# A change to a kernel

A Trainium2 kernel in Tile. Each change is traced through the code before it is run; then its result is given, and at the end why.

## The inputs

From the reference program:

~~~python
D_MODEL = 1024
BATCH = 1
SEQ = 256
DEPTH = 2
EPS = 1e-6
GLA_HEADS = 4
GLA_DK = 128
GLA_DV = 256
GLA_GATE_RANK = 16
GLA_GATE_TAU = 16.0
GLA_CHUNK = 64
GLA_PROJ = GLA_HEADS * (2 * GLA_DK + 2 * GLA_DV) + GLA_GATE_RANK
SWA_HEADS = 16
SWA_KV_HEADS = 4
SWA_GROUP = SWA_HEADS // SWA_KV_HEADS
SWA_HEAD_DIM = 64
SWA_WINDOW = 128
SWA_BLOCK = 128
ROT_DIM = SWA_HEAD_DIM // 4
ROPE_THETA = 500000.0
PEER_HEADS = 8
PEER_N_KEYS = 128
PEER_EXPERTS = PEER_N_KEYS * PEER_N_KEYS
PEER_TOPK = 16
PEER_QDIM = 256
PEER_BLOCK = 128
CHUNK = 64
Q_BLOCK = 128
D_FF = 4 * D_MODEL
A_HEADS = 4
A_DQK = 128
A_DV = D_MODEL // A_HEADS
B_HEADS = 8
B_NOPE = 128
B_ROPE = 64
B_VDIM = D_MODEL // B_HEADS
B_QLORA = 384
B_KVLORA = 256
ROPE_THETA_2 = 10000.0
N_A = DEPTH // 2
N_B = DEPTH - N_A
A_PROJ = A_HEADS * (2 * A_DQK + A_DV) + D_MODEL + 2 * A_HEADS
_drawn_inputs = setup_inputs
def setup_inputs(seed=0):
    out = dict(first_inputs(seed))
    for name, value in second_inputs(seed + 1).items():
        if name != "x":
            out[name + "_2"] = value
    return out
def setup_inputs(seed=0):
    import zlib
    import numpy as np
    out = dict(_drawn_inputs(seed))
    spreads = {}
    factors = {'norm_g': 3.314,
     'gla_b_g2': 4.359,
     'gla_norm_g': 7.062,
     'kv_mod_b': 6.407,
     'kv_norm_g': 8.0,
     'swa_sinks': 8.0,
     'mod_b_2': 2.682,
     'norm_g_2': 3.094,
     'a_head_norm_2': 8.0,
     'b_q_norm_2': 8.0,
     'kv_mod_b_2': 8.0,
     'kv_norm_2': 8.0,
     'kv_lora_norm_2': 8.0}
    for name, (base, spread) in spreads.items():
        noise = np.random.default_rng([zlib.crc32(name.encode()), seed]).standard_normal(out[name].shape)
        drawn = base * np.exp(spread * noise) if base else spread * noise
        out[name] = __import__('jax').numpy.asarray(drawn.astype(out[name].dtype))
    for name, factor in factors.items():
        out[name] = (out[name] * factor).astype(out[name].dtype)
    return out
~~~

## The kernel

This version passes the check below. Parts that the changes do not touch are left out, as marked.

~~~python
from collections import deque
from contextlib import ExitStack
import numpy as np
import concourse.bass as bass
import concourse.tile as tile
from concourse import act_sets, mybir
from concourse._compat import with_exitstack
F32 = mybir.dt.float32
F32R = mybir.dt.float32r
I32 = mybir.dt.int32
U32 = mybir.dt.uint32
AF = mybir.ActivationFunctionType
ALU = mybir.AluOpType
X = mybir.AxisListType.X
PSUM = bass.MemoryType.PSUM
TABLES = {n: i for i, n in enumerate(act_sets.set_names())}
T = 256
D = 1024
KD = D // 128
# ... lines 20 to 42 left out
def _constants():
# ... lines 44 to 48 left out
    def rot(head, half):
# ... lines 50 to 55 left out
    out["rot1"] = rot(64, 8)
    out["rot2"] = rot(64, 32)
    out["cmask"] = (p[:, None] <= f[None, :]) & (p[:, None] // 64 == f[None, :] // 64)
    swa = np.full((128, 384), NEG)
# ... lines 60 to 71 left out
    out["sel"] = sel.reshape(128, 512)
# ... lines 73 to 85 left out
def _om(w):
    k, n = w.shape
    w = w.reshape(k // 128, 128, n // 128, 128)
    return [w[:, :, j].transpose(1, 0, 2).reshape(128, k) for j in range(n // 128)]
def _kom(w):
    k, n = w.shape
    b = w.reshape(k // 128, 128, n // 128, 128).transpose(1, 0, 2, 3).reshape(128, -1)
    return [b[:, i:i + 1024] for i in range(0, b.shape[1], 1024)]
def _km(w):
    return [w[k:k + 128] for k in range(0, w.shape[0], 128)]
def _pad(w, n):
    return np.concatenate([w, np.zeros((w.shape[0], n - w.shape[1]), w.dtype)], 1)
def _weight_chunks(a):
    c = []
    def zipped(*lists):
        return [x for group in zip(*lists) for x in group]
    w = a["gla_w_in"][0]
    c += zipped(_km(w[:, 2048:3072]), _km(w[:, 1024:2048]))
    c += _om(_pad(w[:, 3072:3088], 128))
# ... lines 105 to 111 stand in the diff
        r += [v[:, j] for j in range(128)]
# ... lines 113 to 138 stand in the diff
    c += _km(w[:, 1024:2048])
    c += _om(np.repeat(w[:, 3072:3080], 32, axis=1))
    c += zipped(_om(w[:, 512:1024]), _om(w[:, :512]))
    og = w[:, 2048:3072].reshape(4, 2, 128, 2, 512).transpose(3, 0, 2, 1, 4)
    c += [og[e, i].reshape(128, 1024) for e in range(2) for i in range(4)]
    c += _km(a["a_w_out_2"][0])
    c += ffn(0)
    wd = a["w_dkv_2"]
    c += _kom(np.concatenate([wd, wd[:, 256:320]], 1))
    c += _kom(a["b_w_qa_2"][0])
    wu = a["w_ukv_2"].reshape(256, 8, 256)
    kn = _om(wu[:, :, :128].reshape(256, 1024))
    c += [np.concatenate(kn[4 * i:4 * i + 4], 1) for i in range(2)]
    c += _km(wu[:, :, 128:].reshape(256, 1024))
    wb = a["b_w_qb_2"][0].reshape(384, 8, 192)
    for j in range(4):
        rope = np.concatenate([wb[:, 2 * j, 128:], wb[:, 2 * j + 1, 128:]], 1)
        c.append(np.concatenate(_om(rope) + _om(wb[:, 2 * j, :128]), 1))
        c += _om(wb[:, 2 * j + 1, :128])
# ... lines 158 to 173 left out
def _mods(base, parts):
    for q in parts:
        MOD_ORDER.extend(range(base + 8 * q, base + 8 * q + 8))
# ... lines 177 to 184 left out
def _mod_tiles(a):
    def rows(w):
        return w.T.reshape(-1, 128, D)
# ... lines 188 to 196 left out
def _columns(a):
    def col(v):
        return np.asarray(v).reshape(-1, 128).T
# ... lines 200 to 214 left out
class Stream:
    RAW, HI, LO = 3, 3, 3
    def __init__(self, k, dram):
        self.k, self.nc, self.dram = k, k.nc, dram
        self.off = [0]
        for w in WIDTHS:
            self.off.append(self.off[-1] + 128 * w)
# ... lines 222 to 226 left out
            t = self.k.wpool.tile([128, 1024], F32, name="wraw", bufs=self.RAW)
# ... lines 228 to 231 left out
    def high(self, upto):
        while self.nh < min(upto, len(WIDTHS)):
            i, w = self.nh, WIDTHS[self.nh]
            t = self.k.wpool.tile([128, 1024], F32R, name="whi", bufs=self.HI)
            self.nc.scalar.copy(t[:, :w], self.raw[i][:, :w])
            self.hi[i] = t
            self.nh += 1
    def low(self, upto):
        while self.nl < min(upto, len(WIDTHS)):
            i, w = self.nl, WIDTHS[self.nl]
            t = self.k.wpool.tile([128, 1024], F32R, name="wlo", bufs=self.LO)
            self.nc.vector.tensor_sub(t[:, :w], self.raw.pop(i)[:, :w], self.hi[i][:, :w].bitcast(F32))
            self.lo[i] = t
            self.nl += 1
    def prepare(self, ahead=0):
        i = self.at + ahead
        self.high(i + self.HI)
        self.low(i + self.LO)
        self.load(i + self.LO + self.RAW)
    def next(self, budget=1400, prepare=True):
        i = self.at
        if prepare:
            self.prepare()
            self.k.pump(budget)
        self.at += 1
        return self.hi.pop(i), self.lo.pop(i)
class Region:
    def __init__(self, ap):
        self.ap, self.at, self.tags = ap, 0, {}
    def tile(self, shape, dtype, name=None, tag=None, bufs=1):
        n = int(np.prod(shape[1:]))
        key = tag or name
        if key not in self.tags:
            self.tags[key] = ([self.cut(n) for _ in range(bufs)], [0])
# ... lines 266 to 271 stand in the diff
        self.at += n
        return t
class Stats:
    def __init__(self, k, pool, dim, n, name=None):
        self.k, self.pool, self.dim, self.n, self.name = k, pool, dim, n, name
        self.seen, self.squares, self.ready, self.first = 0, deque(), deque(), True
        self.ss = k.pw([128, T])
    def add(self, src):
        q = self.pool.tile([128, T], F32, name="sq", tag="sq", bufs=6)
        self.k.nc.scalar.activation(q, src, AF.Square)
        self.squares.append((self.seen, q))
        self.seen += 1
    def pairs(self, lag=0):
        while self.squares and self.squares[0][0] + lag < self.seen:
# ... lines 286 to 294 left out
            self.ready.append((i, q))
    def sums(self):
        while self.ready:
            i, q = self.ready.popleft()
            self.k.nc.tensor.matmul(self.ss, self.k.ones, q, start=self.first, stop=i == self.n - 1,
                                    skip_group_check=True)
            self.first = False
    def close(self):
# ... lines 303 to 306 left out
        r = k.keep.tile([128, T], F32, name="r", tag="r") if self.name is None else \
            self.pool.tile([128, T], F32, name=self.name, tag=self.name)
        nc.scalar.activation(r, self.ss, AF.Ln, scale=1.0 / self.dim, bias=k.eps)
        nc.scalar.activation(r, r, AF.Exp, scale=-0.5)
        return r
class Kernel:
    def __init__(self, ctx, tc, ins, out, dump=None, stop=None):
# ... lines 314 to 317 left out
        self.live = []
# ... lines 319 to 339 left out
        for _ in self.mod_gen or ():
# ... lines 341 to 350 left out
    def col(self, name, i=0, n=1):
        o = COLS[name][0] + i
        return self.cols[:, o:o + n]
# ... lines 354 to 358 left out
    def pw(self, shape):
        return self.psum.tile(shape, F32, name="w", tag="w", bufs=4)
    def pacc(self):
        return [self.psum.tile([128, 512], F32, name="acc", tag="acc", bufs=4) for _ in range(4)]
# ... lines 363 to 371 left out
    def linear(self, out, x, chunk, n=KD, at=0):
        wh, wl = chunk
# ... lines 374 to 376 left out
    def linears(self, outs, x, each=lambda: None):
        n = len(outs)
        for c in range(n):
            wh, wl = self.w.next()
            for i in range(8):
                k, j = divmod(8 * c + i, n)
                s = slice(i * 128, (i + 1) * 128)
                self.mm3(outs[j], (wh[:, s], wl[:, s]), (x[0][:, k], x[1][:, k]), k == 0, k == KD - 1)
            each()
    def accumulate(self, acc, chunk, x, first, last, each=lambda d: None):
        wh, wl = chunk
# ... lines 388 to 393 left out
    def tokens(self, acc, x, chunk, k, first, last):
        wh, wl = chunk
# ... lines 396 to 402 left out
    def mods(self, lo, hi, pool, bufs, ahead=2, each=False, c=None):
        tiles = {}
# ... lines 405 to 414 left out
        if c is not None and not each:
            self.act_c()
        for i in range(lo, hi):
# ... lines 418 to 420 left out
            self.nc.vector.scalar_tensor_tensor(t, t, 1.0, self.cact, op0=ALU.mult, op1=ALU.mult,
                                                accum_out=self.modc[:, n:n + 1])
            if each:
                self.nc.vector.tensor_add(self.modc[:, n:n + 1], self.modc[:, n:n + 1], self.col("modb", n))
            elif n % 8 == 7:
                self.nc.vector.tensor_add(self.modc[:, n - 7:n + 1], self.modc[:, n - 7:n + 1],
                                          self.col("modb", n - 7, 8))
# ... lines 428 to 441 left out
    def rstd(self, pool, srcs, dim, name, between):
        st = Stats(self, pool, dim, len(srcs), name)
        for s in srcs:
            st.add(s)
        between()
        return st.close()
    def x_stats(self, pool, update=lambda d: None):
        st = Stats(self, pool, D, KD)
        for d in range(KD):
            update(d)
            st.add(self.x[:, d])
            if d % 2:
                st.pairs(2)
        self.r = st.close()
    def gain(self, pool, sc, g, name):
        a = pool.tile([128, 8], F32, name=name, tag=name)
        self.nc.vector.scalar_tensor_tensor(a, self.modc[:, sc:sc + 8], 1.0, g, op0=ALU.add,
                                            op1=ALU.mult)
        return a
    def pair(self, pool, n, name, bufs=1):
        return (pool.tile([128, n, T], F32R, name=name + "h", tag=name + "h", bufs=bufs),
# ... lines 463 to 475 stand in the diff
        t = pool.tile([128, T], F32, name="nt", tag="nt", bufs=3)
        nc.vector.scalar_tensor_tensor(t, s, a, r, op0=ALU.mult, op1=ALU.mult)
        if b is None:
            nc.scalar.copy(h[0][:, d], t)
        else:
            nc.scalar.activation(h[0][:, d], t, AF.Identity, bias=b)
        if between is not None:
            between()
        def low():
            hi = h[0][:, d].bitcast(F32)
            if b is None:
                nc.vector.tensor_sub(h[1][:, d], t, hi)
            else:
                nc.vector.scalar_tensor_tensor(h[1][:, d], t, b, hi, op0=ALU.add, op1=ALU.subtract)
        return low
    def xs(self):
        return [self.x[:, d] for d in range(KD)]
    def split(self, pool, src, shape, name, bufs=2):
        h = pool.tile(shape, F32R, name=name + "h", tag=name + "h", bufs=bufs)
        l = pool.tile(shape, F32R, name=name + "l", tag=name + "l", bufs=bufs)
        self.nc.scalar.copy(h, src)
        self.nc.vector.tensor_sub(l, src, h.bitcast(F32))
        return h, l
    def evacuate(self, acc, dst):
        for i, (a, d) in enumerate(zip(acc, dst)):
            (self.nc.vector.tensor_copy if i % 2 else self.nc.scalar.copy)(d, a)
    def add_gated(self, pool, acc, x, g, first=False):
        chunk = self.w.next(prepare=False)
        st = Stats(self, pool, D, KD)
        def each(d):
            self.nc.vector.scalar_tensor_tensor(self.x[:, d], self.part(acc, d), self.modc[:, g + d:g + d + 1],
                                                self.x[:, d], op0=ALU.mult, op1=ALU.add)
            st.add(self.x[:, d])
            if d % 2:
                st.pairs(2)
        self.accumulate(acc, chunk, x, first, True, each)
        self.r = st.close()
    def add_sandwich(self, pool, acc, x, g, gn, last=False):
        nc = self.nc
        gg = pool.tile([128, 8], F32, name="gg", tag="gg")
        nc.vector.tensor_mul(gg, self.modc[:, g:g + 8], gn)
        chunk = self.w.next(prepare=False)
        st = Stats(self, pool, D, KD, "ry")
        def each(d):
            st.add(self.part(acc, d))
            if d % 2:
                st.pairs(2)
        self.accumulate(acc, chunk, x, False, True, each)
        ry = st.close()
        def update(d):
            t = pool.tile([128, T], F32, name="nt", tag="nt", bufs=3)
            nc.vector.scalar_tensor_tensor(t, self.part(acc, d), gg[:, d:d + 1], ry, op0=ALU.mult, op1=ALU.mult)
# ... lines 528 to 543 left out
        nc.vector.tensor_scalar(a, a, self.col(inv), None, op0=ALU.mult)
# ... lines 545 to 560 left out
        nc.scalar.activation(c, a, AF.Sin, scale=0.5)
# ... lines 562 to 566 left out
    def rotate(self, pool, ps, rot, cos, sin, outs, scale=1.0):
        nc = self.nc
        xs = pool.tile([128, T], F32, name="rx", tag="rx", bufs=3)
        nc.scalar.copy(xs, ps)
        yield
        p = self.pw([128, T])
        nc.tensor.matmul(p, rot, xs, start=True, stop=True)
        t = pool.tile([128, T], F32, name="rt", tag="rt", bufs=2)
        nc.vector.tensor_mul(t, p, sin)
        nc.vector.tensor_mul(xs, xs, cos)
        for part, dst in outs:
            nc.vector.tensor_add(dst[part], xs[part], t[part])
        yield
    def run(self):
        nc, tc, ctx = self.nc, self.tc, self.ctx
        self.wpool = ctx.enter_context(tc.tile_pool(name="wpool", bufs=1))
        self.keep = ctx.enter_context(tc.tile_pool(name="keep", bufs=1))
        self.psum = ctx.enter_context(tc.tile_pool(name="psum", bufs=1, space=PSUM))
# ... lines 585 to 591 left out
        self.modc = self.keep.tile([128, 224], F32, name="modc")
# ... lines 593 to 609 left out
    def step(self):
        for g in list(self.live):
            try:
                next(g)
            except StopIteration:
                self.live.remove(g)
    def head_norm(self, P, o, scale, ss):
        junk = P.tile([128, 256], F32, name="junk", tag="junk", bufs=2)
        self.nc.scalar.activation(junk, o, AF.Square, scale=scale, accum_out=ss)
    def head_rstd(self, rr, ss):
        nc = self.nc
        nc.scalar.activation(rr, ss, AF.Ln, scale=1.0 / 256, bias=self.eps)
        nc.scalar.activation(rr, rr, AF.Exp, scale=-0.5)
# ... lines 623 to 654 left out
    def gla(self):
        with self.tc.tile_pool(name="gla", bufs=1, reuse_waits="tile") as P:
            self._gla(P)
    def _gla(self, P):
# ... lines 659 to 663 left out
        for _ in range(3):
# ... lines 665 to 668 left out
        og, acc = [self.pw([128, 512]) for _ in range(4)], self.pacc()
        ga = P.tile([128, 8], F32, name="ga")
        for k in range(KD):
# ... lines 672 to 679 left out
            low = self.normed_tile(P, self.x[:, k], self.r, ga[:, k:k + 1], self.modc[:, k:k + 1], h, k,
# ... lines 681 to 757 left out
        def head(hd):
# ... lines 759 to 793 left out
            self.head_out(o[:, hd], hd, oT, self.col("gla_g", 0, 2))
            yield
        acc = self.pacc()
        starts = {1: [gates(0)], 2: [gates(1)], 6: [head(0)], 7: [head(1)], 8: [head(2)], 9: [head(3)]}
        for n in range(19):
            if n == 7:
                self.mod_rate = 1.75
            if n < 9:
                p = self.pw([128, T])
                self.linear(p, h, w.next())
                if n == 0:
                    nc.scalar.copy(gl, p)
                elif n % 2:
                    nc.scalar.copy(ks[:, n // 2], p)
                else:
                    nc.scalar.activation(qs[:, n // 2 - 1], p, AF.Copy, scale=128.0 ** -0.5)
            elif n < 12:
                self.pump(0)
            else:
                i = n - 12
                self.accumulate(acc, w.next(), (oT[0][:, i], oT[1][:, i]), i == 0, False)
            self.live += starts.get(n, [])
            self.step()
        self.finish_mods()
        self.add_gated(P, acc, (oT[0][:, 7], oT[1][:, 7]), 16)
    def peer(self, l):
        nc, tc, w = self.nc, self.tc, self.w
        base = 48 * l
        with tc.tile_pool(name=f"peer{l}", bufs=1, reuse_waits="tile") as Q:
            AG = Q.tile([128, 128, T], F32, name="AG")
            with tc.tile_pool(name=f"peeru{l}", bufs=1, reuse_waits="tile") as P:
                self._peer_u(P, AG, l, base)
            if l == 0:
                self.late = self.later.enter_context(tc.tile_pool(name="rope1", bufs=1, side="right"))
            with tc.tile_pool(name=f"peerv{l}", bufs=1, reuse_waits="tile") as P:
# ... lines 829 to 831 left out
                for j in range(127):
                    if j == 16 and l == 0:
                        self.rotary = [self.late.tile([128, T], F32, name=n) for n in ("cos", "sin")]
                        scratch = [AG[:, i] for i in range(3)]
                        scratch[0] = scratch[0].bitcast(I32)
                        self.bg.append(self.rope("inv1", *self.rotary, scratch))
                    if j == 2:
                        self.start_mods(mods, 0.62 if l == 0 else 0.5)
                    while ahead < min(128, j + 2):
                        wp[ahead] = self.split(P, AG[:, ahead], [128, T], "W", 3)
                        ahead += 1
                    self.accumulate(acc, w.next(), wp.pop(j), j == 0, False)
                self.finish_mods()
                self.tables("natural_log_exp_and_others")
# ... lines 846 to 855 stand in the diff
        t4 = lambda n, name, dt=F32: Z.tile([128, n], dt, name)
        bhsk = lambda t: t.rearrange("p (b h s k) -> p b h s k", b=2, h=8, s=2)
        sk = t4(256, "sk").rearrange("p (s n) -> p s n", s=2)
        nc.sync.dma_start(sk, self.ins["subkeys"][l])
        V, I, If = bhsk(t4(512, "V")), bhsk(t4(512, "I", U32)), bhsk(t4(512, "If"))
        C = t4(256, "C").rearrange("p (b h k) -> p b h k", b=2, h=8)
        CI = t4(256, "CI", U32).rearrange("p (b h k) -> p b h k", b=2, h=8)
# ... lines 863 to 867 left out
        sm = t4(32, "sm").rearrange("p (n b h) -> p n b h", n=2, b=2)
        gT = P.tile([128, 2, T], F32, name="gT")
        iT = P.tile([128, 2, T], F32, name="iT")
        iota16 = self.iota[:, None, 0:16].to_broadcast([128, 16, 16])
        wide = [128, 16, 16]
        def best(items):
            n = (len(items) and items[0][2].shape[-1]) + 70
# ... lines 875 to 886 left out
        def topk_head(hd):
            yield from best([(V[:, b, hd, s], I[:, b, hd, s], S[:, b, hd, s])
                             for b in range(2) for s in range(2)])
            for b in range(2):
                nc.vector.tensor_tensor(cand[:, b].rearrange("p (a k) -> p a k", a=16),
                                        V[:, b, hd, 0, :, None].to_broadcast(wide),
                                        V[:, b, hd, 1, None, :].to_broadcast(wide), op=ALU.add)
# ... lines 894 to 901 left out
            for n, (s, b) in enumerate(each):
                nc.vector.tensor_tensor(eq[:, n], PA[:, s, b, :, None].to_broadcast(wide), iota16,
                                        op=ALU.is_equal)
            yield 1350
            for n, (s, b) in enumerate(each):
# ... lines 907 to 912 left out
        def topk_end():
# ... lines 914 to 927 left out
            for b in range(2):
# ... lines 929 to 933 left out
                nc.scalar.copy(gT[:, 0, t], p[:, 0])
                nc.scalar.activation(gT[:, 1, t], p[:, 0], AF.Copy, scale=-1.0)
                nc.scalar.copy(iT[:, 0:2, t], p[:, 1:3])
                yield -1
        banks = [a.rearrange("p (u i) -> p u i", u=4) for a in self.pacc()]
        done = {"tiles": 0, "tokens": 0}
        def place():
            iota4 = self.iota[:, None, :].to_broadcast([128, 4, 128])
            made = {}
            for n in range(T // 4 + 2):
                if n >= 2:
                    m, d = n - 2, done["tiles"]
                    dst = AG[:, :, 4 * m:4 * m + 4].rearrange("p i t -> p t i")
# ... lines 947 to 954 left out
                if n < T // 4:
                    o1 = P.tile([128, 4, 128], F32, name="o1", tag="o1", bufs=2)
                    o2 = P.tile([128, 4, 128], F32, name="o2", tag="o2", bufs=2)
                    s = slice(4 * n, 4 * n + 4)
                    nc.vector.tensor_tensor(o1, iota4, iT[:, 0, s, None].to_broadcast([128, 4, 128]),
                                            op=ALU.is_equal)
                    t = 4 * n + 3
                    nc.vector.tensor_scalar(o2[:, 3], self.iota, iT[:, 1, t:t + 1], gT[:, 0, t:t + 1],
                                            op0=ALU.is_equal, op1=ALU.mult)
                    for u in range(3):
                        t = 4 * n + u
                        nc.scalar.activation(o2[:, u], self.iota, AF.Abs, scale=-1.0,
                                             bias=iT[:, 1, t:t + 1])
                    for u in range(3):
                        t = 4 * n + u
                        nc.scalar.activation(o2[:, u], o2[:, u], AF.Relu, scale=gT[:, 1, t:t + 1],
                                             bias=gT[:, 0, t:t + 1])
                    made[n] = (o1, o2)
                yield 1e9
        def query(i, p):
            q = Z.tile([128, T], F32, "q", bufs=3)
            nc.scalar.copy(q, p)
            yield
            ps = self.pw([128, 2, 128])
            for b in range(2):
                nc.tensor.matmul(ps[:, b], q[:, b * 128:(b + 1) * 128], sk[:, i % 2], start=True, stop=True)
            nc.scalar.copy(S[:, :, i // 2, i % 2], ps)
            if i % 2:
                self.bg.append(topk_head(i // 2))
                if i == 15:
# ... lines 985 to 997 stand in the diff
            self.step()
        def evac(j, p):
            n = done["tokens"]
            if n < T:
                nc.scalar.activation(AG[:, j, n:], p[:, n:], AF.Gelu)
            if n:
                ge = P.tile([128, T], F32, name="ge", tag="ge", bufs=2)
                nc.scalar.activation(ge[:, :n], p[:, :n], AF.Gelu)
                nc.vector.tensor_mul(AG[:, j, :n], AG[:, j, :n], ge[:, :n])
            done["tiles"] = j + 1
        prev = None
        for j in range(128):
            if j == 90:
                self.finish(TK)
            if TK not in self.bg and not self.live and PL is not None:
                if next(PL, None) is None:
                    PL = None
            ch = w.next()
            p = self.pw([128, T])
            self.linear(p, h, ch)
            self.step()
            if prev is not None:
# ... lines 1020 to 1022 left out
        for _ in PL or ():
            pass
    def swa(self):
        with self.tc.tile_pool(name="swa", bufs=1, reuse_waits="tile") as P:
            self._swa(P)
        self.later.close()
    def _swa(self, P):
        nc, w = self.nc, self.w
        rot = self.const("rot1", P)
        mask = self.const("swa", P)
        kz = P.tile([128, 4, T], F32, name="kz")
        nc.gpsimd.memset(kz, 0.0)
        vz = P.tile([128, 4, 2, 128], F32, name="vz")
# ... lines 1036 to 1065 stand in the diff
            yield from self.rotate(P, p, rot, cos, sin, [(slice(0, 128), q)])
            sm = P.tile([128, 2, 384], F32, name="sm", tag="sm", bufs=4)
            st = P.tile([128, 2, 12], F32, name="st", tag="st", bufs=4)
            kv = 2 * (j // 4)
            heads = (8 * (j // 4) + j % 4, 8 * (j // 4) + j % 4 + 4)
            for e in range(2):
                ps = self.pw([128, 384])
                nc.tensor.matmul(ps[:, 0:128], q[:, 0:128], kz[:, kv + e, 0:128], start=True, stop=True)
                nc.tensor.matmul(ps[:, 128:384], q[:, 128:256], kz[:, kv + e], start=True, stop=True)
                nc.vector.scalar_tensor_tensor(sm[:, e], ps, 0.125, mask, op0=ALU.mult, op1=ALU.add)
            yield from self.softmax(P, sm, st, [self.col("sinks", hd) for hd in heads])
            pT = yield from self.transposed(P, sm)
            po = self.pw([128, T])
            for e in range(2):
                nc.tensor.matmul(po[:, :128], vz[:, kv + e, 0], pT[e][:, 0], start=e == 0, stop=e == 1)
            for e in range(2):
                nc.tensor.matmul(po[:, 128:], vz[:, kv + e, 0], pT[e][:, 1], start=e == 0, stop=False)
                nc.tensor.matmul(po[:, 128:], vz[:, kv + e, 1], pT[e][:, 2], start=False, stop=e == 1)
# ... lines 1084 to 1095 stand in the diff
                self.live.append(attend(n, p))
            else:
                i = n - 8
                self.accumulate(acc, w.next(), (oT[0][:, i], oT[1][:, i]), i == 0, False)
            self.step()
        assert not self.live
        self.add_gated(P, acc, (oT[0][:, 7], oT[1][:, 7]), 48 + 16)
    def softmax(self, P, sm, st, sinks):
        nc = self.nc
        rm = st[:, :, 0:3]
        parts = [(e, b, (slice(0, 128), slice(128, 384))[b]) for e in range(2) for b in range(2)]
        nc.vector.tensor_reduce(rm, sm.rearrange("p e (m k) -> p e m k", m=3), axis=X, op=ALU.max)
        nc.vector.tensor_tensor(rm[:, :, 1:2], rm[:, :, 1:2], rm[:, :, 2:3], op=ALU.max)
        if sinks is not None:
            for e in range(2):
                nc.vector.tensor_scalar(rm[:, e, 0:2], rm[:, e, 0:2], sinks[e], None, op0=ALU.max)
            for e in range(2):
                nc.vector.tensor_scalar(st[:, e, 8:10], rm[:, e, 0:2], sinks[e], -1.0, op0=ALU.subtract,
                                        op1=ALU.mult)
        nc.vector.tensor_scalar(st[:, :, 4:6], rm[:, :, 0:2], -1.0, None, op0=ALU.mult)
        yield
        for e, b, s in parts:
            nc.scalar.activation(sm[:, e, s], sm[:, e, s], AF.Exp, bias=st[:, e, 4 + b:5 + b],
                                 accum_out=st[:, e, 6 + b:7 + b])
        if sinks is not None:
            nc.scalar.activation(st[:, :, 8:10], st[:, :, 8:10], AF.Exp)
            nc.vector.tensor_add(st[:, :, 6:8], st[:, :, 6:8], st[:, :, 8:10])
        nc.vector.reciprocal(st[:, :, 10:12], st[:, :, 6:8])
        yield
        for e, b, s in parts:
            nc.scalar.activation(sm[:, e, s], sm[:, e, s], AF.Copy, scale=st[:, e, 10 + b:11 + b])
        yield
    def transposed(self, P, sm):
        nc, out = self.nc, []
        for e in range(2):
            pt = self.pw([128, 3, 128])
            for m in range(3):
                nc.tensor.transpose(pt[:, m], sm[:, e, m * 128:(m + 1) * 128], self.ident)
            t = P.tile([128, 3, 128], F32, name="pT", tag="pT", bufs=4)
            nc.scalar.copy(t, pt)
            out.append(t)
        yield
        return out
    def final_norm(self):
        nc = self.nc
        with self.tc.tile_pool(name="fin", bufs=1, reuse_waits="tile") as P:
            r = self.r
            self.r = None
            def update(d):
                nc.vector.scalar_tensor_tensor(self.x[:, d], self.x[:, d], self.col("final_g", d), r,
                                               op0=ALU.mult, op1=ALU.mult)
            self.x_stats(P, update)
    def mlstm(self):
        self.late = self.later.enter_context(self.tc.tile_pool(name="rope2", bufs=1, side="right"))
        self.rotary = [self.late.tile([128, T], F32, name=n) for n in ("cos", "sin")]
        scratch = [self.late.tile([128, T], d, name=n) for n, d in (("pi", I32), ("a", F32), ("k", F32))]
        with self.tc.tile_pool(name="mlstm", bufs=1, reuse_waits="tile") as P:
            self._mlstm(P, scratch)
    def _mlstm(self, P, scratch):
# ... lines 1155 to 1161 stand in the diff
        nc.gpsimd.memset(reset, 1.0)
        nc.gpsimd.memset(reset[:, :, 0:1], 0.0)
        low = P.tile([128, 4, 64], F32, name="low")
        nc.gpsimd.memset(low, 0.0)
        nc.gpsimd.memset(low[:, :, 0:1], -3.0e38)
        kd = P.tile([128, H, 2, 2, 128], F32, name="kd")
        nc.gpsimd.memset(kd, 0.0)
        qz = P.tile([128, H, 2, 2, 128], F32, name="qz")
# ... lines 1170 to 1193 left out
        oT = self.pair(P, 8, "oT")
        def gates():
            nc.scalar.activation(A, fp, AF.Abs)
            nc.scalar.activation(A, A, AF.Exp, scale=-1.0)
            nc.scalar.activation(A, A, AF.Ln, bias=self.one)
            yield
            nc.vector.scalar_tensor_tensor(flat(fp), flat(fp), 0.0, flat(A), op0=ALU.min, op1=ALU.subtract)
            nc.vector.tensor_tensor_scan(out=flat(B), data0=flat(reset), data1=flat(fp), initial=0.0,
                                         op0=ALU.mult, op1=ALU.add)
            nc.vector.tensor_sub(A, ip, B)
            nc.vector.tensor_tensor_scan(out=flat(M), data0=flat(low), data1=flat(A), initial=-3.0e38,
# ... lines 1205 to 1207 left out
            mb = mp[:, 0:4, None].to_broadcast([128, 4, 64])
            nc.vector.tensor_tensor(M, M, mb, op=ALU.max)
            nc.vector.tensor_tensor(wk, A, M[:, :, 63:64].to_broadcast([128, 4, 64]), op=ALU.subtract)
# ... lines 1211 to 1281 left out
        acc = self.pacc()
        for k in range(KD):
            self.tokens(acc, h, w.next(), k, k == 0, k == KD - 1)
            if k == 0:
                self.start_mods(self.mods(168, 190, P, 4, 3, c="c2"), 0.8)
                self.bg.append(self.rope("inv2", *self.rotary, scratch))
# ... lines 1288 to 1290 left out
        for n in range(10):
            p = self.pw([128, T])
            self.linear(p, h, w.next())
            i = n // 2 - 1
            if n < 2:
                nc.scalar.activation(flat((ip, fp)[n]), p, AF.Identity, bias=self.col("gates_b", n))
            elif n % 2 == 0:
                nc.scalar.copy(ks[:, i], p)
            else:
                nc.scalar.activation(qs[:, i], p, AF.Copy, scale=128.0 ** -0.5)
            if n in starts:
                self.live.append(starts.pop(n))
            self.step()
        for e in range(2):
            acc = [self.psum.tile([128, 512], F32, name="acc", tag="acc", bufs=4) for _ in range(2)]
            for c in range(4):
                wh, wl = w.next()
                for kk in range(2):
                    k, s = 2 * c + kk, slice(512 * kk, 512 * kk + 512)
                    for b in range(2):
                        t = slice(b * 128, (b + 1) * 128)
                        for m, (x, y) in enumerate(((0, wh), (0, wl), (1, wh))):
                            nc.tensor.matmul(acc[b], h[x][:, k, t], y[:, s], start=k == 0 and m == 0,
                                             stop=k == KD - 1 and m == 2, skip_group_check=True)
                n = 10 + 4 * e + c
                if n in starts:
                    self.live.append(starts.pop(n))
                self.step()
# ... lines 1319 to 1322 left out
            self.live += [gated(2 * e), gated(2 * e + 1)]
        acc = self.pacc()
        for i in range(7):
            self.accumulate(acc, w.next(), (oT[0][:, i], oT[1][:, i]), i == 0, False)
            self.step()
        assert not self.live
        self.finish_mods()
        self.add_sandwich(P, acc, (oT[0][:, 7], oT[1][:, 7]), 112 + 16, self.col("norm_g2", 8, 8))
    def ffn(self, l):
        nc, w = self.nc, self.w
# ... lines 1333 to 1352 stand in the diff
                self.accumulate(acc, w.next(), y.popleft(), j == 0, False)
            self.finish_mods()
            self.add_sandwich(P, acc, y.popleft(), base + 40, self.col("norm_g2", 32 * l + 24, 8), l == 1)
    def mla(self):
        with self.tc.tile_pool(name="mla", bufs=1, reuse_waits="tile") as P:
            self._mla(P)
        self.later.close()
    def _mla(self, P):
        nc, w = self.nc, self.w
        rot = self.const("rot2", P)
        mask = self.const("mla", P)
        kr = P.tile([128, 2, T], F32, name="kr")
# ... lines 1365 to 1377 stand in the diff
        self.step()
        st = Stats(self, P, 256, 2, "rk")
        for i in range(2):
            st.add(ck[:, i])
# ... lines 1382 to 1388 stand in the diff
            nc.scalar.copy(qa[:, i], outs[i])
            st.add(qa[:, i])
        kn = P.tile([128, 8, T], F32, name="kn")
        for i in range(2):
            ch = w.next()
            for j in range(4):
                p = self.pw([128, T])
                self.linear(p, cn, ch, 2, 2 * j)
# ... lines 1397 to 1403 stand in the diff
            self.tokens(acc, cn, w.next(), k, k == 0, k == 1)
        self.evacuate(acc, [v[:, b, 512 * e:512 * e + 512] for b in range(2) for e in range(2)])
        oT = self.pair(P, 8, "oT")
        scale = 192.0 ** -0.5
        def attend(j, p, q2):
            qr = P.tile([128, T], F32, name="qr", tag="qr", bufs=3)
            yield from self.rotate(P, p, rot, cos, sin, [(slice(0, 128), qr)])
            sm = P.tile([128, 2, 384], F32, name="sm", tag="sm", bufs=4)
            st = P.tile([128, 2, 12], F32, name="st", tag="st", bufs=4)
            for e in range(2):
                hd = 2 * j + e
                ps = self.pw([128, 384])
                nc.tensor.matmul(ps[:, 0:128], q2[:, e, 0:128], kn[:, hd, 0:128], start=True, stop=False)
                nc.tensor.matmul(ps[:, 0:128], qr[:, 0:128], kr[:, e, 0:128], start=False, stop=True)
                nc.tensor.matmul(ps[:, 128:384], q2[:, e, 128:256], kn[:, hd], start=True, stop=False)
                nc.tensor.matmul(ps[:, 128:384], qr[:, 128:256], kr[:, e], start=False, stop=True)
                nc.vector.scalar_tensor_tensor(sm[:, e], ps, scale, mask, op0=ALU.mult, op1=ALU.add)
            yield from self.softmax(P, sm, st, None)
            pT = yield from self.transposed(P, sm)
            for e in range(2):
                hd = 2 * j + e
                s = slice(hd * 128, (hd + 1) * 128)
                po = self.pw([128, T])
                nc.tensor.matmul(po[:, :128], v[:, 0, s], pT[e][:, 0], start=True, stop=True)
                nc.tensor.matmul(po[:, 128:], v[:, 0, s], pT[e][:, 1], start=True, stop=False)
                nc.tensor.matmul(po[:, 128:], v[:, 1, s], pT[e][:, 2], start=False, stop=True)
                nc.scalar.copy(oT[0][:, hd], po)
                nc.vector.tensor_sub(oT[1][:, hd], po, oT[0][:, hd].bitcast(F32))
            yield
        for j in range(4):
            q2 = P.tile([128, 2, T], F32, name="q2", tag="q2", bufs=3)
            ch = w.next()
            pr = self.pw([128, T])
            self.linear(pr, qn, ch, 3, 0)
            p = self.pw([128, T])
            self.linear(p, qn, ch, 3, 3)
            self.live.append(attend(j, pr, q2))
            self.step()
            nc.scalar.copy(q2[:, 0], p)
            p = self.pw([128, T])
            self.linear(p, qn, w.next(), 3, 0)
            nc.scalar.copy(q2[:, 1], p)
            self.step()
        acc = self.pacc()
        for j in range(7):
            self.accumulate(acc, w.next(), (oT[0][:, j], oT[1][:, j]), j == 0, False)
            self.step()
        assert not self.live
        self.add_sandwich(P, acc, (oT[0][:, 7], oT[1][:, 7]), 160 + 16, self.col("norm_g2", 40, 8))
# ... lines 1453 to 1482 left out
~~~

## The check

Each version is built for the chip and then run in the instruction-level simulator with its race detector on. The run must end, and the outputs must be finite and agree with the reference within bounds. A version can fail by a data race, a semaphore race, a deadlock, NaN or inf, wrong values, a read of memory that it has not written, or a refusal by the build. The simulator fills memory that was never written with NaN and refuses most reads of bytes that still belong to an earlier tile. Tile gives a tile its slot at its first write; tiles of one tag take their slots in the order in which the code first writes them, while other ready work may be reordered; a deadlock over slots is found when the kernel is built.

## Change 1, to the kernel above

~~~diff
--- before.py
+++ after.py
@@ -105,7 +105,7 @@
     c += zipped(_om(w[:, 512:1024]), _om(w[:, :512]))
     c += _km(a["gla_w_out"][0])
     def peer(l):
-        r = _kom(a["peer_w_q"][l][:, :256]) + _om(a["peer_w_q"][l][:, 256:])
+        r = _kom(a["peer_w_q"][l][:, :384]) + _om(a["peer_w_q"][l][:, 384:])
         u = a["peer_u"][l].reshape(128, 128, 8, 128)
         v = a["peer_v"][l].reshape(128, 128, 1024)
         r += [u[:, j].transpose(2, 1, 0).reshape(128, 1024) for j in range(128)]
@@ -113,26 +113,24 @@
         return r
     c += peer(0)
     kv = a["kv_w"]
-    vw = kv[:, 256:].reshape(2, 4, 128, 256)
-    c += [vw[i].transpose(1, 0, 2).reshape(128, 1024) for i in range(2)]
-    c += _kom(kv[:, :256])
+    c += _kom(kv)
     heads = []
     for j in range(8):
         lo = 8 * (j // 4) + j % 4
         heads += [lo, lo + 4]
     wq = a["swa_w_q"][0].reshape(D, 16, 64)[:, heads].reshape(D, D)
     wo = a["swa_w_out"][0].reshape(16, 64, D)[heads].reshape(D, D)
-    c += _kom(wq[:, :256]) + _om(wq[:, 256:])
+    c += _kom(wq[:, :384]) + _om(wq[:, 384:])
     c += _km(wo)
     c += peer(1)
     def ffn(l):
         w1 = a["ffn_w1_2"][l]
-        r = _kom(w1[:, :256])
+        r = _kom(w1[:, :384])
         w1 = _om(w1)
         w2 = _km(a["ffn_w2_2"][l])
         for j in range(32):
-            if j + 2 < 32:
-                r.append(w1[j + 2])
+            if j + 3 < 32:
+                r.append(w1[j + 3])
             r.append(w2[j])
         return r
     w = a["a_w_in_2"][0]
@@ -266,6 +264,8 @@
         tiles, at = self.tags[key]
         at[0] += 1
         t = tiles[at[0] % bufs]
+        if len(shape) == 3:
+            t = t.rearrange("p (a b) -> p a b", a=shape[1])
         return t if dtype == F32 else t.bitcast(dtype)
     def cut(self, n):
         t = self.ap[:, self.at:self.at + n]
@@ -463,13 +463,34 @@
                 pool.tile([128, n, T], F32R, name=name + "l", tag=name + "l", bufs=bufs))
     def normed(self, pool, srcs, r, a, b, name):
         nc = self.nc
-        h = self.pair(pool, len(srcs), name) if isinstance(name, str) else name
+        n = srcs.shape[1]
+        h = self.pair(pool, n, name) if isinstance(name, str) else name
         late = None
-        for d, s in enumerate(srcs):
-            late = self.normed_tile(pool, s, r, a[:, d:d + 1], None if b is None else b[:, d:d + 1], h, d, late)
-            if d == 3:
+        def low(s, f):
+            nc.vector.tensor_sub(h[1][:, s], f, h[0][:, s].bitcast(F32))
+        d = 0
+        for m in (1, 1, 2, 2, 2):
+            m = min(m, n - d)
+            if m <= 0:
+                break
+            s = slice(d, d + m)
+            u = pool.tile([128, 2, T], F32, name="nu", tag="nu", bufs=2)[:, :m]
+            f = pool.tile([128, 2, T], F32, name="nf", tag="nf", bufs=3)[:, :m]
+            nc.vector.tensor_tensor(u, srcs[:, s], r[:, None, :].to_broadcast([128, m, T]), op=ALU.mult)
+            for i in range(m):
+                k = d + i
+                if b is None:
+                    nc.scalar.activation(f[:, i], u[:, i], AF.Copy, scale=a[:, k:k + 1])
+                else:
+                    nc.scalar.activation(f[:, i], u[:, i], AF.Identity, scale=a[:, k:k + 1], bias=b[:, k:k + 1])
+            nc.scalar.copy(h[0][:, s], f)
+            if late is not None:
+                low(*late)
+            late = (s, f)
+            d += m
+            if d == 4 and n == KD:
                 self.w.prepare()
-        late()
+        low(*late)
         return h
     def normed_tile(self, pool, s, r, a, b, h, d, between=None):
         nc = self.nc
@@ -846,10 +867,10 @@
                 self.add_gated(P, acc, wp.pop(127), base + 40)
     def _peer_u(self, P, AG, l, base):
         nc, w = self.nc, self.w
-        R = Region(AG[:, 0:8].rearrange("p a t -> p (a t)"))
+        R = Region(AG[:, 0:10].rearrange("p a t -> p (a t)"))
         a = self.gain(P, base + 32, self.col("norm_g", 16 * l + 8, 8), "pa")
         h = self.pair(P, KD, "h")
-        self.normed(R, self.xs(), self.r, a, self.modc[:, base + 24:base + 32], h)
+        self.normed(R, self.x, self.r, a, self.modc[:, base + 24:base + 32], h)
         tail = AG[:, 90:128].rearrange("p a t -> p (a t)")
         S = tail[:, 0:4096].rearrange("p (b h s n) -> p b h s n", b=2, h=8, s=2)
         Z = Region(tail[:, 4096:])
@@ -985,13 +1006,13 @@
                     self.bg.append(TK)
             yield
         TK, PL = topk_end(), place()
-        outs = [self.pw([128, T]) for _ in range(2)]
+        outs = [self.pw([128, T]) for _ in range(3)]
         self.linears(outs, h)
         self.tables("gelu_and_others")
         for i, p in enumerate(outs):
             self.live.append(query(i, p))
             self.step()
-        for i in range(2, 16):
+        for i in range(3, 16):
             p = self.pw([128, T])
             self.linear(p, h, w.next(1800))
             self.live.append(query(i, p))
@@ -1036,30 +1057,28 @@
         nc.gpsimd.memset(vz, 0.0)
         a1 = self.gain(P, 104, self.col("kv_norm_g", 0, 8), "ka")
         a2 = self.gain(P, 56, self.col("norm_g", 16, 8), "qa")
-        hk = self.normed(P, self.xs(), self.r, a1, self.modc[:, 96:104], "hk")
-        pv = self.pw([128, 2, T])
+        hk = self.normed(P, self.x, self.r, a1, self.modc[:, 96:104], "hk")
+        outs = [self.pw([128, T]) for _ in range(4)]
+        self.linears(outs, hk)
+        h = self.normed(P, self.x, self.r, a2, self.modc[:, 48:56], "h")
+        cos, sin = self.rotary
         for i in range(2):
-            wh, wl = w.next()
-            for kk in range(4):
-                k = 4 * i + kk
-                s = slice(kk * 256, (kk + 1) * 256)
+            self.live.append(self.rotate(P, outs[i], rot, cos, sin, [(slice(0, 64), kz[:, 2 * i]),
+                                                                     (slice(64, 128), kz[:, 2 * i + 1])]))
+        self.step()
+        vs = P.tile([128, 2, T], F32, name="vs")
+        for i in range(2):
+            nc.scalar.copy(vs[:, i], outs[2 + i])
+        def values():
+            for i in range(2):
+                p = self.pw([128, 2, 128])
                 for b in range(2):
-                    t = slice(b * 128, (b + 1) * 128)
-                    for n, (x, y) in enumerate(((hk[0], wh), (hk[0], wl), (hk[1], wh))):
-                        nc.tensor.matmul(pv[:, b], x[:, k, t], y[:, s],
-                                         start=k == 0 and b == 0 and n == 0, stop=k == KD - 1 and n == 2,
-                                         skip_group_check=True)
-        h = self.normed(P, self.xs(), self.r, a2, self.modc[:, 48:56], "h")
-        outs = [self.pw([128, T]) for _ in range(2)]
-        self.linears(outs, hk)
-        cos, sin = self.rotary
-        for g in range(4):
-            c = 64 * (g % 2)
-            nc.scalar.copy(vz[:, g, :, c:c + 64], pv[:, :, g * 64:(g + 1) * 64])
-        for i, p in enumerate(outs):
-            self.live.append(self.rotate(P, p, rot, cos, sin, [(slice(0, 64), kz[:, 2 * i]),
-                                                               (slice(64, 128), kz[:, 2 * i + 1])]))
-        self.step()
+                    nc.tensor.transpose(p[:, b], vs[:, i, b * 128:(b + 1) * 128], self.ident)
+                for g in range(2):
+                    c = slice(64 * g, 64 * g + 64)
+                    nc.scalar.copy(vz[:, 2 * i + g, :, c], p[:, :, c])
+                yield
+        self.live.append(values())
         oT = self.pair(P, 8, "oT")
         def attend(j, p):
             q = P.tile([128, T], F32, name="q", tag="q", bufs=4)
@@ -1084,12 +1103,12 @@
             nc.scalar.copy(oT[0][:, j], po)
             nc.vector.tensor_sub(oT[1][:, j], po, oT[0][:, j].bitcast(F32))
             yield
-        outs = [self.pw([128, T]) for _ in range(2)]
+        outs = [self.psum.tile([128, T], F32, name="acc", tag="acc", bufs=4) for _ in range(3)]
         self.linears(outs, h, self.step)
-        self.live += [attend(j, outs[j]) for j in range(2)]
+        self.live += [attend(j, outs[j]) for j in range(3)]
         self.step()
         acc = self.pacc()
-        for n in range(2, 15):
+        for n in range(3, 15):
             if n < 8:
                 p = self.pw([128, T])
                 self.linear(p, h, w.next())
@@ -1155,7 +1174,7 @@
         nc, w = self.nc, self.w
         H = 4
         a = self.gain(P, 120, self.col("norm_g2", 0, 8), "ma")
-        h = self.normed(P, self.xs(), self.r, a, self.modc[:, 112:120], "h")
+        h = self.normed(P, self.x, self.r, a, self.modc[:, 112:120], "h")
         cmask = self.const("cmask", P)
         sel = self.const("sel", P)
         reset = P.tile([128, 4, 64], F32, name="reset")
@@ -1333,20 +1352,20 @@
         base = 112 + 48 * l
         with self.tc.tile_pool(name=f"ffn{l}", bufs=1, reuse_waits="tile") as P:
             a = self.gain(P, base + 32, self.col("norm_g2", 32 * l + 16, 8), "fa")
-            h = self.normed(P, self.xs(), self.r, a, self.modc[:, base + 24:base + 32], "h")
+            h = self.normed(P, self.x, self.r, a, self.modc[:, base + 24:base + 32], "h")
             def square(p):
                 z = P.tile([128, T], F32, name="z", tag="z", bufs=2)
                 nc.scalar.activation(z, p, AF.Relu)
                 nc.vector.tensor_mul(z, z, z)
-                return self.split(P, z, [128, T], "y", 3)
-            outs = [self.pw([128, T]) for _ in range(2)]
+                return self.split(P, z, [128, T], "y", 4)
+            outs = [self.pw([128, T]) for _ in range(3)]
             self.linears(outs, h)
             y = deque(square(p) for p in outs)
             acc = self.pacc()
             for j in range(31):
                 if j == 1 and l == 0:
                     self.start_mods(self.mods(190, 224, P, 5, 4, c="c2"), 0.62)
-                if j + 2 < 32:
+                if j + 3 < 32:
                     p = self.pw([128, T])
                     self.linear(p, h, w.next())
                     y.append(square(p))
@@ -1365,13 +1384,13 @@
         nc.gpsimd.memset(kr, 0.0)
         a1 = self.gain(P, 216, self.col("kv_norm2", 0, 8), "ka")
         a2 = self.gain(P, 168, self.col("norm_g2", 32, 8), "qa")
-        hk = self.normed(P, self.xs(), self.r, a1, self.modc[:, 208:216], "hk")
+        hk = self.normed(P, self.x, self.r, a1, self.modc[:, 208:216], "hk")
         outs = [self.pw([128, T]) for _ in range(3)]
         self.linears(outs, hk)
         ck = P.tile([128, 2, T], F32, name="ck")
         for i in range(2):
             nc.scalar.copy(ck[:, i], outs[i])
-        h = self.normed(P, self.xs(), self.r, a2, self.modc[:, 160:168], "h")
+        h = self.normed(P, self.x, self.r, a2, self.modc[:, 160:168], "h")
         cos, sin = self.rotary
         self.live.append(self.rotate(P, outs[2], rot, cos, sin, [(slice(0, 64), kr[:, 0]),
                                                                  (slice(64, 128), kr[:, 1])]))
@@ -1382,7 +1401,7 @@
         outs = [self.pw([128, T]) for _ in range(2)] + [self.pacc()[0][:, :T]]
         self.linears(outs, h, self.step)
         rk = st.close()
-        cn = self.normed(P, [ck[:, i] for i in range(2)], rk, self.col("kv_lora", 0, 2), None, "cn")
+        cn = self.normed(P, ck, rk, self.col("kv_lora", 0, 2), None, "cn")
         qa = P.tile([128, 3, T], F32, name="qa3")
         st = Stats(self, P, 384, 3, "rq")
         for i in range(3):
@@ -1397,7 +1416,7 @@
                 nc.scalar.copy(kn[:, 4 * i + j], p)
             if i == 0:
                 rq = st.close()
-                qn = self.normed(P, [qa[:, i] for i in range(3)], rq, self.col("b_q_norm", 0, 3), None, "qn")
+                qn = self.normed(P, qa, rq, self.col("b_q_norm", 0, 3), None, "qn")
         v = P.tile([128, 2, D], F32, name="v")
         acc = self.pacc()
         for k in range(2):
~~~

### Trace

1. The diff, in order.
 - `_weight_chunks`: peer, `wq` and FFN put 384 columns in `_kom` instead of 256; `kv` becomes one `_kom`; FFN pairs `w1[j + 3]` with `w2[j]`.
 - `Region.tile`: 3-D shapes are rearranged.
 - `normed`: works on groups of 1,1,2,2,2 tiles with tags "nu" (2 bufs) and "nf" (3 bufs).
 - `_peer_u`: the region grows to `AG[:, 0:10]`, three `outs`, loop from 3.
 - `_swa`: four `outs` in tag "w", V made feature-major in `vs` and transposed by `values()`; three query `outs` in tag "acc"; three `attend` generators started together; loop `range(3, 15)`.
 - `ffn`: three `outs`, "y" bufs 4. `_mlstm`, `_mla`: `normed` takes tensors.

2. Does the weight order match the consumers? `_kom` of 384 columns gives 8·3·128 = 3072 columns, so 3 chunks; `linears` with n=3 takes 3 and uses `divmod(8*c+i, 3)` as (k, j), the same k-major order. Peer: 3 + 13 = 16. KV: 4096 columns, 4 chunks, as 2 + 2 before. `wq`: 3 + 5 = 8. FFN: 3 + 29 + 32 = 64 = 2 + 30 + 32. Every chunk of these groups stays 1024 wide. The order and count agree.

3. `normed`. n=8: d runs 0,1,2,4,6,8; `prepare` fires once at d=4. n=3: m is 1,1,1, then 0 and break. n=2: 1,1, break. Each `u[:, i]` is written by the Vector `tensor_tensor` before ACT reads it, `f` is written for all m before `copy`, and `low(*late)` reads f one group later, with three "nf" bufs. A per-partition `scale` and `bias` are what the Trainium skill says an ACTIVATE takes as `[128,1]` pointer operands. In the region, 2·512 + 3·512 = 2560 columns, and `AG[:, 0:10]` holds 10·256 = 2560. It fits exactly.

4. Space: "nu" is 4 KiB and "nf" 6 KiB per partition; "y" adds 2 KiB and "vs" 2 KiB. In the peer phase, where AG takes 128 KiB, the growth lies inside AG. The other phases do not carry AG; their full totals cannot be formed from the printed lines.

5. Peer PSUM. Three of four "w" slots hold `outs`; the first `step` copies `outs[0]` to q, the second takes the fourth slot for query 0's `ps`, the third takes the slot of `outs[0]`. At i=3, `p` takes a free slot: query 0's `ps` and `outs[1]` are both already copied. No cycle here.

6. FFN. At j, `y[j+3]` is written while `y[j]` waits; that is 4 live pairs with bufs=4, and the slot comes from `y[j-1]`, consumed by the accumulate before. The last `popleft` gives y[31]. Consistent.

7. SWA values. `outs[2+i]` holds features of kv heads 2i and 2i+1 on partitions; the transposes give tokens by features, and `p[:, :, c]` with c = 64g goes to `vz[:, 2*i + g, :, c]`, which is the old placement. `vs` is copied before `values()` is stepped. The three steps inside `linears(outs, h, self.step)` run the K rotations to their end and both trips of `values`, before any `attend` reads kz or vz.

8. `attend` has how many stages? First `next`: rotate copies `xs`, yields (s1). Then rotate's matmul and q (s2). Scores and maxima, up to softmax's first yield (s3). Exp (s4). Scaling (s5). `transposed` (s6). Then po and `nc.scalar.copy(oT[0][:, j], po)` (s7). So oT[:, j] is first written on the seventh advance.

9. Slots for three generators together. After the lone `self.step()` (s1 for j=0,1,2), n=3 gives s2, n=4 s3, n=5 s4, n=6 s5, n=7 s6, n=8 s7. Generator 3 is one step behind, generator 4 two. "sm" has 4 bufs: generator 4 reaches s3 at n=6 and wants a fifth, while sm of generator 0 is last read by the transposes at n=7, later in code. Is that a cycle? It holds two "w" slots for its `ps`; the other two let p_rot of generator 5, p of n=7 and the transposes of generator 0 proceed, and these free the sm. Likewise "pT": six wanted at n=7 with 4 bufs; generator 2's two `pt` hold two "w" slots, generator 5's `ps` pass through the others once sm of generator 1 is free, then generator 0's po gets a slot and frees pT. With other ready work allowed past, no cycle follows from the printed lines.

10. Is oT[:, 0] ready for the output projection? In the loop, for n ≥ 8, `i = n - 8` and `self.accumulate(acc, w.next(), (oT[0][:, i], oT[1][:, i]), i == 0, False)` runs before `self.step()` of that trip. At n=8 it reads oT[0][:, 0] and oT[1][:, 0].
 - Before the change: s1 at the lone step, then n=2 s2, 3 s3, 4 s4, 5 s5, 6 s6, 7 s7. The write came in the step of n=7, one trip ahead of the read.
 - After: the loop begins at n=3, so six further advances end at n=8. The write falls in the step of n=8, after the accumulate has been issued.
 Could something else advance generator 0? It enters `self.live` only after `linears` has returned; `step` is called once before the loop and once per trip. `w.next` calls `pump`, whose body is left out; the printed users give it `self.bg`, and `attend` is never put there.
 Could anything else write oT earlier? Generators 1 and 2 reach s7 also at n=8, in the same step; `pair` only makes the tiles. So at the accumulate of n=8 not one byte of oT has been written, and dependencies follow code order, so the later copy is held behind this read instead of feeding it.

11. The other trips: n=9 reads i=1, written in the step of n=8; n=10 reads i=2, same step; n=11 reads i=3, written at n=9. Only i=0 is hit, but on every schedule. `_mla` keeps its own lead and is not shifted.

12. Weighing: weight order, grouped norm, the region and PSUM slots hold. The lost trip in `_swa` is certain: the first output-projection matmuls read oT[:, 0] before any write. The forecast is an unwritten read, met at the read itself, ahead of any NaN that it would carry onward; a build complaint about it would be a lesser variant.

Verdict before the run: it reads memory that it has not written, or goes out of bounds (chance of passing: 4 in 100).

### Result

The version deadlocked.

~~~text
DeadlockException: Deadlock detected!
Tile sm_13058 (needed by I-13063, InstTensorScalarPtr from kernel.py::1094) is waiting for a slot of tag 'sm' (without tag= or offset=, a tile's tag is its name) of pool 'swa' (bufs=4); all of that tag's slots are held by sm_12870, sm_12887, sm_12904, sm_12982.
Tile wraw_13089 (needed by I-13090, InstDMACopy from kernel.py::227) is waiting for a slot of tag 'wraw' (without tag= or offset=, a tile's tag is its name) of pool 'wpool' (bufs=3); all of that tag's slots are held by wraw_12844, wraw_12935, wraw_13013.
Tile w_13115 (needed by I-13116, InstMatmult from kernel.py::1152) is waiting for a slot of tag 'w' (without tag= or offset=, a tile's tag is its name) of pool 'psum' (bufs=4); all of that tag's slots are held by w_13060, w_13064, w_13075, w_13084.
If the tiles on a line above must be live at the same time, raise bufs= for their tag or give some of them another tag.
  line 1497, in kernel: with tile.TileContext(nc) as tc:
~~~

## Trying a fix

Tag "sm" has four slots, held by sm_12870, sm_12887, sm_12904 (`attend` 0 to 2) and sm_12982 (`attend` 3). `attend` 4 writes sm_13058 at n=6, line 1094; the transposes that free the first come only at n=7. Their w_13115 (line 1152) finds its slots held: w_13060 and w_13064 are `attend` 4's scores, w_13075 `attend` 5's rotation, w_13084 the `p` of n=7. Likely Vector work behind I-13063 stalls, the weight split freeing wraw slots included.

`range(3, 15)` set it off, dropping one `step`. A second `self.step()` before the loop restores it: transposes at n=6 precede `attend` 4's scores, and step 10's unwritten `oT` is filled at n=7. Five "sm" slots would leave that read. Three generators also need six "pT" slots.

~~~diff
--- before.py
+++ after.py
@@ -1108,4 +1108,5 @@
         self.live += [attend(j, outs[j]) for j in range(3)]
         self.step()
+        self.step()
         acc = self.pacc()
         for n in range(3, 15):
@@ -1151,5 +1152,5 @@
             for m in range(3):
                 nc.tensor.transpose(pt[:, m], sm[:, e, m * 128:(m + 1) * 128], self.ident)
-            t = P.tile([128, 3, 128], F32, name="pT", tag="pT", bufs=4)
+            t = P.tile([128, 3, 128], F32, name="pT", tag="pT", bufs=6)
             nc.scalar.copy(t, pt)
             out.append(t)
~~~

Every slot of "sm", "pT", "rx", "st" and "w" in `_swa` is now released in code before the next tile needs it, and `oT[:, 0]` is written at n=7, read at n=8. The last generator still ends at n=14, so the assert holds. "pT" grows by 3 KiB per partition in `swa` and `mla`, whose totals are not fully printed. Faults in later phases, which the deadlock may have hidden, are the larger risk. Chance of passing: 80 in 100.

The patched version passed the check.

The run confirms that the second `self.step()` together with six "pT" slots passes the check; the patched version was not run on a chip. It cures both the slot order and the early `oT` read, and keeps the three generators. "Three generators also need six "pT" slots" is not proven: neither hunk was run alone. `mla` shares `transposed`, so its "pT" grows too. The stalled Vector work remains a likelihood.

## Why change 1 failed

The rule comes from the check's text: a tile takes its slot at its first write, and tiles of one tag are first written in code order. When every slot of its tag is held, a tile therefore waits for the last use of some earlier holder, and that use must not itself need what the waiting work holds. Here `sm` waited for `w` and `w` for `sm`.

Before the change, trip n=2 supplied the advance that put the first transposes ahead of the fifth `sm` in one step.

The second fault has its own rule: dependencies follow code order, so a write issued after a read cannot feed it. Step 10 counted that rightly. The deadlock came first, so the unwritten read was never reported by a run.

On a chip. The build stops while the instructions are being ordered, so no program exists and nothing reaches a chip.

The trace in hindsight. Step 9 went wrong. It found the fifth `sm` at n=6 and the last reader at n=7, then closed with "the other two let p_rot of generator 5, p of n=7 and the transposes of generator 0 proceed". That is three claimants for two slots. It assumed that ready work would pass the blocked Vector instruction and free one in time. Listing the tag "w" allocations in code order would have shown four tiles, the two `ps`, that rotation's `p` and the `p` of n=7, before `pt = self.pw([128, 3, 128])`, with the two `ps` unable to leave. The reader of the `p` of n=7 also comes after that line in code. The reader of the rotation's `p` comes before it but behind `attend` 4's blocked Vector instruction, and the message shows that this slot was still held.

Its `pT` remark was closed the same way: six tiles at n=7 against `bufs=4`, with generator 0's `po` only at n=8. Whether that alone would stop the build was not run, since the patched version raised the count along with the added step.

Step 10's count holds, but the build stopped before any read. Step 12 therefore ranked a later failure first, and its statement that the PSUM slots hold repeats the error of step 9.

To carry over. When a change shifts the stages of generators that share tags, by starting more together or by dropping a step, list each tag's first writes and last reads in code order. If a tile needs a slot whose last reader comes later in code, check whether that reader itself needs a slot held by the waiting work, without counting on reordering to free one.
